# A change to a kernel

A Trainium2 kernel in raw Bass. Each change is traced through the code before it is run; then its result is given, and at the end why.

## The inputs

From the reference program:

~~~python
D_MODEL = 2048
BATCH = 1
SEQ = 256
DEPTH = 1
CHUNK = 64
EPS = 1e-6
ATTN_HEADS = 16
ATTN_KV_HEADS = 2
ATTN_HEAD_DIM = 64
ATTN_GROUP = ATTN_HEADS // ATTN_KV_HEADS
ATTN_WIDTH = ATTN_HEADS * ATTN_HEAD_DIM
ATTN_KV_WIDTH = ATTN_KV_HEADS * ATTN_HEAD_DIM
WINDOW = 128
WINDOW_CHUNKS = WINDOW // CHUNK
HG_WIDTH = D_MODEL - ATTN_WIDTH
HG_EXPAND = 128
HG_HEADS = HG_WIDTH // HG_EXPAND
HG_KEY_DIM = HG_EXPAND
HG_VAL_DIM = HG_WIDTH // HG_HEADS
HG_KEY_WIDTH = HG_HEADS * HG_KEY_DIM
D_MIX = ATTN_WIDTH + HG_WIDTH
D_FF = 5632
CONV_WIDTH = 3
SPLIT_SIZES = (ATTN_WIDTH, ATTN_KV_WIDTH, ATTN_KV_WIDTH, HG_KEY_WIDTH, HG_KEY_WIDTH, HG_WIDTH, HG_WIDTH)
SPLIT_POINTS = tuple(int(s) for s in np.cumsum(SPLIT_SIZES)[:-1])
D_IN_PROJ = int(sum(SPLIT_SIZES))
kernel_name = "hybrid_swa_hgrn2_convffn"
_drawn_inputs = setup_inputs
def setup_inputs(seed: int = 0) -> dict:
    key = jax.random.key(seed)
    ks = jax.random.split(key, 16)
    nrm = jax.random.normal
    return {
        "x": nrm(ks[0], (BATCH, SEQ, D_MODEL), jnp.float32),
        "attn_norm": 1.0 + 0.02 * nrm(ks[1], (DEPTH, D_MODEL), jnp.float32),
        "w_in": nrm(ks[2], (DEPTH, D_MODEL, D_IN_PROJ), jnp.float32) * D_MODEL ** -0.5,
        "q_norm": 1.0 + 0.02 * nrm(ks[3], (DEPTH, ATTN_HEAD_DIM), jnp.float32),
        "k_norm": 1.0 + 0.02 * nrm(ks[4], (DEPTH, ATTN_HEAD_DIM), jnp.float32),
        "attn_sinks": 0.5 * nrm(ks[5], (DEPTH, ATTN_HEADS), jnp.float32),
        "hg_lb_logits": 0.5 * nrm(ks[6], (DEPTH + 1, HG_KEY_WIDTH), jnp.float32),
        "hg_norm": 1.0 + 0.02 * nrm(ks[7], (DEPTH, HG_VAL_DIM), jnp.float32),
        "w_out": nrm(ks[8], (DEPTH, D_MIX, D_MODEL), jnp.float32) * D_MIX ** -0.5,
        "ffn_norm": 1.0 + 0.02 * nrm(ks[9], (DEPTH, D_MODEL), jnp.float32),
        "w_ffn_up": nrm(ks[10], (DEPTH, D_MODEL, 2 * D_FF), jnp.float32) * D_MODEL ** -0.5,
        "ffn_conv_w": nrm(ks[11], (DEPTH, CONV_WIDTH, 2 * D_FF), jnp.float32) * CONV_WIDTH ** -0.5,
        "ffn_conv_b": 0.01 * nrm(ks[12], (DEPTH, 2 * D_FF), jnp.float32),
        "w_ffn_down": nrm(ks[13], (DEPTH, D_FF, D_MODEL), jnp.float32) * D_FF ** -0.5,
    }
def setup_inputs(seed=0):
    import zlib
    import numpy as np
    out = dict(_drawn_inputs(seed))
    spreads = {}
    factors = {'attn_norm': 3.967,
     'q_norm': 8.0,
     'k_norm': 8.0,
     'attn_sinks': 8.0,
     'hg_norm': 6.236,
     'ffn_norm': 11.593,
     'ffn_conv_b': 24.499}
    for name, (base, spread) in spreads.items():
        noise = np.random.default_rng([zlib.crc32(name.encode()), seed]).standard_normal(out[name].shape)
        drawn = base * np.exp(spread * noise) if base else spread * noise
        out[name] = __import__('jax').numpy.asarray(drawn.astype(out[name].dtype))
    for name, factor in factors.items():
        out[name] = (out[name] * factor).astype(out[name].dtype)
    return out
~~~

## The kernel

This version passes the check below. Parts that the changes do not touch are left out, as marked.

~~~python
import concourse.bass as bass
from concourse import mybir
from contextlib import ExitStack
F32 = mybir.dt.float32
F32R = mybir.dt.float32r
I32 = mybir.dt.int32
ACT = mybir.ActivationFunctionType
ALU = mybir.AluOpType
AX = mybir.AxisListType.X
P = 128
D_MODEL, SEQ, CHUNK = 2048, 256, 64
EPS = 1e-6
HEADS, KV_HEADS, HEAD_DIM = 16, 2, 64
HG_HEADS, HG_DIM = 8, 128
D_FF, CONV = 5632, 3
# ... lines 16 to 22 left out
GC = 256
# ... lines 24 to 37 left out
UP_GROUPS = D_FF // GC
UP_PAIRS = D_FF // GT
OUT_GROUPS = D_MODEL // GT
# ... lines 41 to 44 left out
QUADS_OUT = KT // 8
Q_OUT = Q_F0 + 4 * PAIRS
Q_UP = Q_OUT + QUADS_OUT * OUT_GROUPS
Q_DOWN = Q_UP + 2 * UP_GROUPS
# ... lines 49 to 84 left out
G_DOWN = G_UP + 2 * UP_GROUPS
# ... lines 86 to 91 left out
def hybrid_layer(nc, x, attn_norm, w_in, q_norm, k_norm, sinks, lb_logits, hg_norm, w_out,
                 ffn_norm, w_up, conv_w, conv_b, w_down, out):
    ctx = ExitStack()
    with ctx:
# ... lines 96 to 236 left out
        units_used = sem("units_used")
# ... lines 238 to 282 left out
        u_cleared, tap2, tap1, tap0 = sem("u_cleared"), sem("tap2"), sem("tap1"), sem("tap0")
# ... lines 284 to 289 left out
        down_loaded = {piece: [sem(f"down_loaded_{piece}{n}") for n in range(SLOTS)] for piece in "ab"}
        third_sum_loaded = [sem(f"third_sum_loaded{n}") for n in range(SMALL_SLOT)]
        four_loaded = {piece: [sem(f"four_loaded_{piece}{n}") for n in range(SMALL_SLOT)] for piece in "ab"}
# ... lines 293 to 347 left out
        def pieces_of(q):
            return "abc" if is_seven(*divmod(q, QUADRUPLES)) else "ab"
# ... lines 350 to 374 left out
        def slot_of(q, piece, as_lo):
            if SLOT_OF[q] == SMALL_SLOT:
                return slot3["ab".index(piece)][as_lo][:, :, :]
# ... lines 378 to 425 left out
        def _(sp):
# ... lines 427 to 474 left out
            def load_wide(n, ab):
                for half in range(2):
                    for i in range(RING):
                        load_unit(n * 4 + Q_UP + 2 * ab + half, i, w_up_v, 8 * half + 2 * i, 2, n * GT + ab * D_FF, GT)
            with sp.Fori(0, UP_PAIRS - 1) as n:
                for ab in range(2):
                    load_wide(n, ab)
            load_wide(UP_PAIRS - 1, 0)
            for half in range(2):
                load_channels(Q_DOWN - 2 + half, w_up_v, D_FF + (UP_GROUPS - 2 + half) * GC)
            def fetch_sums(pair):
                if pair == 0:
                    sp.wait_ge(gated_lo, UP_GROUPS)
# ... lines 488 to 499 left out
            def load_old(q):
                for r, piece in enumerate("ab"):
# ... lines 502 to 505 left out
            def wait_for_slot(q, piece):
# ... lines 507 to 509 left out
                elif SLOT_OF[q] == 2:
                    wait_until_used(sp, LAST_OLD - {"a": 3, "b": 1, "c": 0}[piece])
                elif SLOT_OF[q] == SMALL_SLOT and piece == "b":
# ... lines 513 to 528 left out
            def load_four(pair, at):
                q = q_of(pair, at)
                for r, piece in enumerate("ab"):
# ... lines 532 to 625 left out
        def _(act):
# ... lines 627 to 714 left out
            def copy_halves(quad, n, banks):
# ... lines 716 to 718 left out
                elif n <= Q_GROUPS:
# ... lines 720 to 822 left out
            def g_slot(j, quad):
                for i in range(RING):
                    make_hi(quad + 1, i)
            def f_slot_of_next(j, quad, last=False):
                act.wait_ge(units_used, (quad + 1) * RING)
                for t in range(TT):
                    done = act.activation(V[:, t, :], bank_ig[j][t][:, OF_I], ACT.Identity, scale=ss[:, t:t + 1])
                done.then_inc(v_made, 1)
                act.wait_ge(silu_q, j + 1)
                act.wait_ge(negated, 1)
                for t in range(TT):
                    done = act.activation(SG[:, t * GC:(t + 1) * GC], bank_ig[j][t][:, OF_G], ACT.Exp,
                                          scale=neg_ss[:, t:t + 1])
                done.then_inc(sg_exp, 1)
                make_hi(quad + 1, 0)
                sigmoid_rest(j * 3 + 2)
                make_hi(quad + 1, 1)
                act.wait_ge(o_made, j + 1)
                for n in range(TT * 2):
                    done = act.activation(SQ[:, n * P:(n + 1) * P], bank_o[:, n * P:(n + 1) * P], ACT.Square,
                                          accum_out=o_ss[:, n:n + 1])
                done.then_inc(o_squared, 1)
                act.wait_ge(o_squared, j + 1)
                act.activation(o_ss[:, :], o_ss[:, :], ACT.Ln, scale=1.0 / HG_DIM, bias=eps[:, :])\
                    .then_inc(o_ln, 1)
                act.wait_ge(o_ln, j + 1)
                act.activation(o_ss[:, :], o_ss[:, :], ACT.Exp, scale=-0.5).then_inc(o_rs, 1)
                make_hi(quad + 1, 2)
                if not last:
                    copy_halves(quad, Q_GROUPS + 2 * j + 2, banks_f[j + 1])
                make_hi(quad + 1, 3)
            q_slot(0, Q_F0 + 1, attention_ends=True)
            for j in range(PAIRS - 1):
                i_slot(j, j * 4 + Q_F0 + 2)
                g_slot(j, j * 4 + Q_F0 + 3)
                f_slot_of_next(j, j * 4 + Q_F0 + 4)
                q_slot(j + 1, j * 4 + Q_F0 + 5)
            i_slot(PAIRS - 1, Q_OUT - 2)
            g_slot(PAIRS - 1, Q_OUT - 1)
            f_slot_of_next(PAIRS - 1, Q_OUT, last=True)
            hg_mix_hi(PAIRS - 1)
            def second_norm(n):
                act.wait_ge(groups_evacuated, G_OUT + n + 1 + BANK_PAIRS)
                c = slice(n * GT, (n + 1) * GT)
                for t in range(TT):
                    second_hi_round(n, t, (CHUNKS + n) * TT + t, bank[4 + t])
                for t in range(TT):
                    act.activation(squares[:, t, c], xt[:, t, c], ACT.Square,
                                   accum_out=ss_part[:, t, n:n + 1]).then_inc(x_squared, 1)
                act.dma_start(parked_v[:, :, c], xt[:, :, c]).then_inc(x2_parked, 16)
            for i in range(RING):
                make_hi(Q_OUT + 2, i)
            for n in range(1, OUT_GROUPS):
                make_hi(Q_OUT + 2 * n + 1, 0)
                second_norm(n - 1)
                for i in range(1, RING):
                    make_hi(Q_OUT + 2 * n + 1, i)
                for i in range(RING):
                    make_hi(Q_OUT + 2 * n + 2, i)
            make_hi(Q_UP + 1, 0)
            second_norm(OUT_GROUPS - 1)
            make_hi(Q_UP + 1, 1)
            act.wait_ge(x_summed, 2)
            for t in range(TT):
                inverse_rms(t, TT + t)
            act.preload_act_table_set("silu_and_others")
            make_hi(Q_UP + 1, 2)
            spread_row(1)
            make_hi(Q_UP + 1, 3)
            for i in range(RING):
                make_hi(Q_UP + 2, i)
            def last_tap(work, c_tile, ab, g):
                act.wait_ge(groups_evacuated, work + BANK_PAIRS + G_UP + 1)
                for c in range(2):
                    col = g * 2 + ab * (N_CONV // 2) + c
                    act.activation(C[:, c_tile, c, :], U[:, c, 2:SEQ + 2], ACT.Identity,
                                   scale=cols[:, col + conv_col(2):col + conv_col(2) + 1],
                                   bias=cols[:, col + C_BIAS:col + C_BIAS + 1]).then_inc(tap2, 1)
            def some_hi(quad, units):
                for i in units:
# ... lines 903 to 920 stand in the diff
                act.wait_ge(ab_made, g + 1 + FREE)
                act.copy(gated[:, g * 2:g * 2 + 2, 0:SEQ], C[:, 1, :, :]).then_inc(gated_hi, 1)
                some_hi(quad, [3])
            def hi_of_sums(g):
                blocks = C[:, 1, :, :].rearrange("p c (t m) -> p (c t) m", t=TT)
                if g == 7:
                    act.wait_ge(x2_parked, 16 * OUT_GROUPS)
                if g > RESIDENT_SUMS:
                    act.wait_ge(sum_parked, 16 * (g - RESIDENT_SUMS))
                act.wait_ge(s_made, g + 1)
                act.copy(gated[:, 2 * g, P:2 * P], blocks[:, 0, :])
                act.copy(s_tiles[g][0][:, :, :], blocks[:, 1:4, :]).then_inc(s_rounded, 1)
            def park_sums(g):
                act.wait_ge(s_split, g + 1)
                act.dma_start(sums_in_dram_v[:, g - RESIDENT_SUMS, :, :], at_the_end.bitcast(F32))\
                    .then_inc(sum_parked, 16)
            for n in range(UP_PAIRS):
                for g in (2 * n, 2 * n + 1):
                    a_work(g, 2 * n + g)
                    if g - 1 in range(RESIDENT_SUMS, SEVENS) and g % 2 == 0:
                        park_sums(g - 1)
                for g in (2 * n, 2 * n + 1):
                    if g == UP_GROUPS - 1:
                        act.wait_ge(sum_parked, 16 * PARKED_SUMS)
                    b_work(g, 2 * n + g + 2)
                    if g - 1 in range(RESIDENT_SUMS, SEVENS) and g % 2 == 1:
                        park_sums(g - 1)
                    if g < SEVENS:
                        hi_of_sums(g)
            def hi_of(pair, at):
                q = q_of(pair, at)
                for piece in pieces_of(q):
                    if piece == "c":
                        act.wait_ge(sums_of_block_made, seven_of(pair, at) + 1)
                    else:
                        wait_for_down(act, q, piece)
                    if q == OLD_RING:
                        act.wait_ge(units_split, {"a": LAST_OLD - 3, "b": LAST_OLD - 1, "c": LAST_OLD}[piece] + 1 + RING)
                    elif q == OLD_RING + 1:
                        act.wait_ge(units_split, LAST_OLD + 1 + RING)
                        wait_until_used(act, {"a": LAST_OLD - 3, "b": LAST_OLD - 2, "c": LAST_OLD - 1}[piece])
                    else:
                        wait_until_used(act, hi_piece_before(q, piece))
                    act.copy(hi_slot(q, piece), raw_of(q, piece)).then_inc(units_hi, 1)
                    if (q, piece) in MERGE_BEHIND:
                        copy_partial(MERGE_BEHIND.index((q, piece)))
            def copy_partial(pair):
                wait_until_used(act, piece_number(q_of(pair, SEVEN_AT[pair][-1]), "c"))
                act.copy(partial, bank_p1(pair)[:, :]).then_inc(partial_copied, 1)
            for pair in range(COLUMN_PAIRS):
                for at in range(QUADRUPLES):
                    if q_of(pair, at) >= OLD_RING:
                        hi_of(pair, at)
                    if pair == 1 and at == 1:
                        act.wait_ge(out_added, 4)
                        act.dma_start(out_v[:, :, out_both(0)], x2[:, :, :]).then_inc(stored, 16)
            for n, (b, t) in enumerate(LAST_BANKS[:-1]):
                act.wait_ge(out_added, 4 + n + 1)
                act.dma_start(out_v[:, t, out_columns(1, b)], x2[:, t, b * GT:(b + 1) * GT]).then_inc(stored, 16)
            for n, half in enumerate((FIRST_HALF, SECOND_HALF)):
                c = out_columns(1, 1)
                act.wait_ge(out_added, 8 + n)
                act.dma_start(out_v[:, 1, c.start + half.start:c.start + half.stop],
                              x2[:, 1, GT + half.start:GT + half.stop]).then_inc(stored, 16)
            act.wait_ge(stored, 16 * (1 + len(LAST_BANKS) + 1))
        @block.vector
        def _(dve):
            def make_lo(quad, i):
                dve.wait_ge(units_hi, quad * RING + i + 1)
                dve.tensor_tensor(w_lo[:, i, :], raw[:, i, :], w_hi[:, i, :].bitcast(F32), ALU.subtract)\
                    .then_inc(units_split, 1)
            def evacuate(banks, n, units, dst):
                dve.wait_ge(units_used, units + RING)
                b0, b1 = banks
                dve.tensor_reduce(dst[:, 0, :], b0[:, :].rearrange("p (h t) -> p t h", h=2), AX, ALU.add)
                dve.tensor_reduce(dst[:, 1, :], b1[:, :].rearrange("p (h t) -> p t h", h=2), AX, ALU.add)\
                    .then_inc(u_summed, 1)
                dve.wait_ge(u_summed, n + 1)
                dve.tensor_tensor(dst, dst, x_rms_row[:, :].rearrange("p (c t) -> p c t", c=1)
                                  .broadcast_to([P, 2, SEQ]), ALU.mult).then_inc(groups_evacuated, 1)
# ... lines 1001 to 1296 left out
                    dve.sem_inc(st_turn, 1)
                    dve.copy_predicated(
                        st_right,
                        level_mask[:, l, :, :].rearrange("p t c -> p (t c)").bitcast(I32)
                        .rearrange("p (n w) -> p n w", w=w),
                        banks[b][:, at:at + P].rearrange("p (n w) -> p n w", w=w)).then_inc(st_written, 1)
                dve.wait_ge(st_written, (n + 1) * NL)
                dve.sem_inc(st_turn, 1)
                dve.copy_predicated(st, block_mask[:, :, :].rearrange("p t c -> p (t c)").bitcast(I32),
                                    banks[1][:, WITHIN:WITHIN + TT * P]).then_inc(st_made, 1)
            def g_slot(j, quad):
                make_lo(quad + 1, 0)
                make_lo(quad + 1, 1)
                gather_scores(j, 0)
                make_lo(quad + 1, 2)
                gather_scores(j, 1)
                make_lo(quad + 1, 3)
            def f_slot_of_next(j, quad, last=False):
                clamp(j * 3 + 2)
                make_lo(quad + 1, 0)
                dve.wait_ge(sg_made, j * 3 + 3)
                for t in range(TT):
                    last_of = dve.scalar_tensor_tensor(GE[:, t, :], bank_ig[j][t][:, OF_G], ss[:, t:t + 1],
                                                       SG[:, t * GC:(t + 1) * GC], ALU.mult, ALU.mult)
                last_of.then_inc(silu_g, 1)
                make_lo(quad + 1, 1)
                dve.wait_ge(o_rs, j + 1)
                dve.wait_ge(silu_g, j + 1)
                for t in range(TT):
                    for h in range(2):
                        n = t * 2 + h
                        last_of = dve.scalar_tensor_tensor(OG[:, t, h, :], bank_o[:, n * P:(n + 1) * P],
                                                           o_ss[:, n:n + 1], GE[:, t, h * P:(h + 1) * P],
                                                           ALU.mult, ALU.mult)
                last_of.then_inc(o_gated, 1)
                make_lo(quad + 1, 2)
                if not last:
                    take_halves(Q_GROUPS + 2 * j + 2, banks_f[j + 1], SG[:, :].rearrange("p (a t) -> p a t", a=2))
                make_lo(quad + 1, 3)
            q_slot(0, Q_F0 + 1, attention_ends=True)
            for j in range(PAIRS - 1):
                i_slot(j, j * 4 + Q_F0 + 2)
                g_slot(j, j * 4 + Q_F0 + 3)
                f_slot_of_next(j, j * 4 + Q_F0 + 4)
                q_slot(j + 1, j * 4 + Q_F0 + 5)
            i_slot(PAIRS - 1, Q_OUT - 2)
            g_slot(PAIRS - 1, Q_OUT - 1)
            f_slot_of_next(PAIRS - 1, Q_OUT, last=True)
            hg_mix_lo(PAIRS - 1)
            def add_to_x(group, units, n):
                dve.wait_ge(units_used, units + RING)
                c = bass.ds(n * GT, GT)
                for t in range(TT):
                    last = dve.tensor_tensor(xt[:, t, c], xt[:, t, c], pair_of(group)[t][:, :], ALU.add)
                last.then_inc(groups_evacuated, 1)
            def second_norm(n):
                for t in range(TT):
                    second_lo_round(n, t, (CHUNKS + n) * TT + t, bank[4 + t])
            for i in range(RING):
                make_lo(Q_OUT + 2, i)
            for n in range(1, OUT_GROUPS):
                add_to_x(G_OUT + n - 1, (Q_OUT + n * QUADS_OUT) * RING, n - 1)
                make_lo(Q_OUT + 2 * n + 1, 0)
                second_norm(n - 1)
                for i in range(1, RING):
                    make_lo(Q_OUT + 2 * n + 1, i)
                for i in range(RING):
                    make_lo(Q_OUT + 2 * n + 2, i)
            add_to_x(G_UP - 1, Q_UP * RING, OUT_GROUPS - 1)
            dve.memset(U[:, :, 0:2], 0.0).then_inc(u_cleared, 1)
            make_lo(Q_UP + 1, 0)
            second_norm(OUT_GROUPS - 1)
            dve.wait_ge(x_squared, 2 * TT + TT * OUT_GROUPS)
            dve.tensor_reduce(ss[:, :], ss_part[:, :, :], AX, ALU.add).then_inc(x_summed, 1)
            for i in range(1, RING):
                make_lo(Q_UP + 1, i)
            for i in range(RING):
                make_lo(Q_UP + 2, i)
            dve.wait_ge(row_made, 2)
            def some_lo(quad, units):
# ... lines 1377 to 1387 stand in the diff
                        dve.wait_ge(before, work * 2 + c + 1)
# ... lines 1389 to 1401 stand in the diff
                b = C[:, 1, :, :].rearrange("p c t -> p (c t)")
                dve.tensor_tensor(b, a, b, ALU.mult).then_inc(ab_made, 1)
                some_lo(quad, [2])
                dve.wait_ge(gated_hi, g + 1)
                dve.tensor_tensor(gated[:, g * 2:g * 2 + 2, SEQ:2 * SEQ], C[:, 1, :, :],
                                  gated[:, g * 2:g * 2 + 2, 0:SEQ].bitcast(F32), ALU.subtract)\
                    .then_inc(gated_lo, 1)
                if g < SEVENS:
                    sums_of_activations(g)
                some_lo(quad, [3])
            def sums_of_activations(g):
                blocks = C[:, 1, :, :].rearrange("p c (t m) -> p (c t) m", t=TT)
                a11, a21, a12, a22 = [blocks[:, n, :] for n in range(4)]
                dve.wait_ge(gated_lo, g + 1)
                dve.tensor_tensor(a22, a21, a22, ALU.subtract).then_inc(summed_step, 1)
                dve.wait_ge(summed_step, 3 * g + 1)
                dve.tensor_tensor(a21, a11, a21, ALU.subtract).then_inc(summed_step, 1)
                dve.wait_ge(summed_step, 3 * g + 2)
                dve.tensor_tensor(a11, a22, a11, ALU.subtract).then_inc(summed_step, 1)
                dve.wait_ge(summed_step, 3 * g + 3)
                dve.tensor_tensor(a12, a11, a12, ALU.add).then_inc(s_made, 1)
            def lo_of_sums(g):
                blocks = C[:, 1, :, :].rearrange("p c (t m) -> p (c t) m", t=TT)
                dve.wait_ge(s_rounded, g + 1)
                dve.tensor_tensor(gated[:, 2 * g, SEQ + P:2 * SEQ], blocks[:, 0, :],
                                  gated[:, 2 * g, P:2 * P].bitcast(F32), ALU.subtract)
                dve.tensor_tensor(s_tiles[g][1][:, :, :], blocks[:, 1:4, :],
                                  s_tiles[g][0][:, :, :].bitcast(F32), ALU.subtract).then_inc(s_split, 1)
            for n in range(UP_PAIRS):
                for g in (2 * n, 2 * n + 1):
                    a_work(g, 2 * n + g)
                for g in (2 * n, 2 * n + 1):
                    b_work(g, 2 * n + g + 2)
                    if g < SEVENS:
                        lo_of_sums(g)
            c0, c1 = slice(0, GT), slice(GT, 2 * GT)
            def free_the_banks(pair):
                wait_until_used(dve, piece_number(q_of(pair, SEVEN_AT[pair][-1]), "c"))
                dve.wait_ge(x2_back, 16 * 4 * (pair + 1))
                dve.tensor_tensor(x2[:, 0, c0], x2[:, 0, c0], bank_q5(pair)[:, :], ALU.add)
                dve.tensor_tensor(x2[:, 1, c0], x2[:, 1, c0], bank_q5(pair)[:, :], ALU.add).then_inc(banks_merged, 1)
                dve.wait_ge(partial_copied, pair + 1)
                dve.tensor_tensor(x2[:, 0, c1], x2[:, 0, c1], bank_p1(pair)[:, :], ALU.add).then_inc(banks_merged, 1)
                dve.tensor_tensor(partial, partial, bank_p6(pair)[:, :], ALU.add).then_inc(banks_merged, 1)
                dve.wait_ge(banks_merged, 4 * pair + 3)
                dve.tensor_tensor(partial_of_p7, partial, bank_p7(pair)[:, :], ALU.add).then_inc(banks_merged, 1)
            def rest_of_merge(pair):
                dve.wait_ge(banks_merged, 4 * pair + 4)
                dve.tensor_tensor(x2[:, 0, c0], x2[:, 0, c0], partial, ALU.subtract)
                dve.tensor_tensor(x2[:, 1, c1], x2[:, 1, c1], partial_of_p7, ALU.add)
                dve.tensor_tensor(x2[:, 1, c0], x2[:, 1, c0], partial_of_p7, ALU.subtract).then_inc(merged, 1)
            def split(q, piece):
                dve.wait_ge(units_hi, piece_number(q, piece) + 1)
                dve.tensor_tensor(lo_slot(q, piece), raw_of(q, piece), hi_slot(q, piece).bitcast(F32),
                                  ALU.subtract).then_inc(units_split, 1)
            def sums_of_weights(pair, at):
                q = q_of(pair, at)
                b12, b22, sum_2 = [raw_of(q, "b")[:, m, :] for m in range(3)]
                sum_3, sum_4 = [raw_of(q, "c")[:, m, :] for m in range(2)]
                wait_for_down(dve, q, "b")
                if third_sum_in_dram(q):
                    dve.wait_ge(third_sum_loaded[SLOT_OF[q]], third_sums_loaded(q))
                else:
                    before = raw_piece_before(q, "c")
                    if before is not None:
                        wait_until_used(dve, before)
                    elif SLOT_OF[q] == 2:
                        wait_until_used(dve, LAST_OLD)
                    dve.tensor_tensor(sum_3, sum_2, b12, ALU.subtract)
                dve.tensor_tensor(sum_4, sum_2, b22, ALU.add).then_inc(sums_of_block_made, 1)
            def lo_of(pair, at):
                q = q_of(pair, at)
                for piece in pieces_of(q):
                    if piece == "b" and is_seven(pair, at):
                        sums_of_weights(pair, at)
                        dve.wait_ge(sums_of_block_made, seven_of(pair, at) + 1)
                    split(q, piece)
                    if (q, piece) == ADDED_BEHIND:
                        add_last(0)
                    if (q, piece) in MERGE_BEHIND:
# ... lines 1482 to 1505 left out
        def _(pe):
# ... lines 1507 to 1511 left out
            def turn_x(n, t):
# ... lines 1513 to 1517 left out
                elif n == 0:
# ... lines 1519 to 1567 left out
            def first_wide(half, i, banks, in_the_middle=None):
                pe.wait_ge(units_split, (Q_UP + half) * RING + i + 1 + RING)
# ... lines 1570 to 1902 left out
            for half in range(2):
                quad_wide(Q_UP + 2 + half, half, banks_up[1])
            with pe.Fori(1, UP_PAIRS - 1) as n:
                for ab in range(2):
                    pe.wait_ge(groups_evacuated, n * 4 + 2 * ab + G_UP)
                    for half in range(2):
                        quad_wide(n * 4 + 2 * ab + half + Q_UP, half, banks_up[ab])
# ... lines 1910 to 1926 left out
            def four(pair, at):
                q = q_of(pair, at)
                for r, piece in enumerate("ab"):
# ... lines 1930 to 1939 left out
            def last_by_banks(pair):
                at = QUADRUPLES - 1
                q = q_of(pair, at)
                def add(n, r, c=slice(0, GT), dst=None, start=False):
                    b, t = LAST_BANKS[n]
                    piece = "ab"[r]
# ... lines 1946 to 1980 left out
            for pair in range(COLUMN_PAIRS):
                for at in range(QUADRUPLES):
# ... lines 1983 to 1989 left out
                    if pair == 0 and at == QUADRUPLES - 1:
                        pe.wait_ge(gated_lo, UP_GROUPS)
# ... lines 1992 to 1995 left out
                    elif is_seven(pair, at):
# ... lines 1997 to 2020 left out
~~~

## The check

Each version is built for the chip and then run in the instruction-level simulator with its race detector on. The run must end, and the outputs must be finite and agree with the reference within bounds. A version can fail by a data race, a semaphore race, a deadlock, NaN or inf, wrong values, a read of memory that it has not written, or a refusal by the build. The simulator fills memory that was never written with NaN and refuses most reads of bytes that still belong to an earlier tile. The race detector takes semaphore waits and drains, with what follows from them, as order. Queue order serves between TensorE's matmuls and transposes, except in the row-tile case below; on another engine it does not order a compute instruction's write after an earlier compute instruction's read, whatever the distance. It also counts as data races, when nothing orders them, two engines on one PSUM bank and 32-partition quadrant, reads included; two matmuls from different row tiles of one tiling mode into one bank and quadrant; and two Pool instructions in which different Q7 cores both read or both write the same 16 partitions, the cores being counted from each operand's start partition. A wait on an engine's compute instruction covers its earlier compute instructions. Most reads of SBUF or PSUM bytes last written under another tensor's name are refused, padding included.

## Change 1, to the kernel above

~~~diff
--- before.py
+++ after.py
@@ -903,18 +903,20 @@
                     if quad < Q_DOWN + 2:
                         make_hi(quad, i)
             def a_work(g, work):
-                quad = work + Q_UP + 3
-                some_hi(quad, [0])
+                last = g == UP_GROUPS - 1
+                quad = work + Q_UP + 3 - last
+                some_hi(quad, [2] if last else [0])
                 if g > 1:
                     act.wait_ge(ab_made, g - 1 + FREE)
                 last_tap(work, 2 * (g % 2), 0, g)
-                some_hi(quad, [1])
+                some_hi(quad, [3] if last else [1])
                 act.wait_ge(tap0, work * 2 + 2)
                 a = C[:, 2 * (g % 2), :, :].rearrange("p c t -> p (c t)")
                 act.activation(a, a, ACT.Silu).then_inc(silu_a, 1)
-                some_hi(quad, [2, 3])
+                if g < UP_GROUPS - 2:
+                    some_hi(quad, [2, 3])
             def b_work(g, work):
-                quad = work + Q_UP + 3
+                quad = work + Q_UP + 3 - (g >= UP_GROUPS - 2)
                 some_hi(quad, [0])
                 last_tap(work, 1, 1, g)
                 some_hi(quad, [1, 2])
@@ -1377,11 +1379,11 @@
                 for i in units:
                     if quad < Q_DOWN + 2:
                         make_lo(quad, i)
-            def taps(work, c_tile, ab, g, quad):
+            def taps(work, c_tile, ab, g, quad, ahead, behind):
                 dst = U[:, :, 2:SEQ + 2]
                 last_narrow = ab == 1 and g == UP_GROUPS - 2
                 evacuate(banks_up[ab][g % 2], work, (Q_UP + 2 * (work // 2) + 2 - last_narrow) * RING, dst)
-                some_lo(quad, [0])
+                some_lo(quad, ahead)
                 for tap, before, after in ((1, tap2, tap1), (0, tap1, tap0)):
                     for c in range(2):
                         col = g * 2 + ab * (N_CONV // 2) + c + conv_col(tap)
@@ -1389,13 +1391,20 @@
                         dve.scalar_tensor_tensor(C[:, c_tile, c, :], U[:, c, tap:tap + SEQ],
                                                  cols[:, col:col + 1], C[:, c_tile, c, :],
                                                  ALU.mult, ALU.add).then_inc(after, 1)
-                some_lo(quad, [1])
+                some_lo(quad, behind)
             def a_work(g, work):
-                taps(work, 2 * (g % 2), 0, g, work + Q_UP + 3)
-                some_lo(work + Q_UP + 3, [2, 3])
+                if g == UP_GROUPS - 1:
+                    dve.wait_ge(tap0, work * 2)
+                    taps(work, 2 * (g % 2), 0, g, work + Q_UP + 2, [1, 2, 3], [])
+                elif g == UP_GROUPS - 2:
+                    taps(work, 2 * (g % 2), 0, g, work + Q_UP + 3, [0], [])
+                else:
+                    taps(work, 2 * (g % 2), 0, g, work + Q_UP + 3, [0], [1, 2, 3])
             def b_work(g, work):
-                quad = work + Q_UP + 3
-                taps(work, 1, 1, g, quad)
+                quad = work + Q_UP + 3 - (g >= UP_GROUPS - 2)
+                if g == UP_GROUPS - 2:
+                    dve.wait_ge(tap0, work * 2)
+                taps(work, 1, 1, g, quad, [0], [1])
                 dve.wait_ge(silu_a, g + 1)
                 dve.wait_ge(tap0, work * 2 + 2)
                 a = C[:, 2 * (g % 2), :, :].rearrange("p c t -> p (c t)")
~~~

### Trace

1. The diff, in order.
 - ACT `a_work`: for g = 21 the quad drops by one, units [2] and [3] replace [0] and [1]. The trailing [2, 3] stays only for g < 20.
 - ACT `b_work`: the quad drops by one for g >= 20.
 - DVE `taps`: gains lists `ahead` and `behind`, which place the `make_lo` calls.
 - DVE `a_work`: three cases; g = 21 gains `dve.wait_ge(tap0, work * 2)`.
 - DVE `b_work`: the quad drops by one for g >= 20; g = 20 gains the same kind of wait.
 - Touched: raw, w_hi, w_lo, U, C, banks_up; semaphores units_hi, units_split, tap0. No new buffer or shape.

2. Constants. UP_GROUPS = 5632 // 256 = 22. The calls `a_work(g, 2 * n + g)` and `b_work(g, 2 * n + g + 2)` show four works per pair, so UP_PAIRS is 11 and work runs 0 to 43. Q_DOWN = Q_UP + 44, so units are made for quads below Q_UP + 46. `first_wide` waits on `(Q_UP + half) * RING + i + 1 + RING`, and `units_split` starts at RING, so make index X feeds PE quad X. Makes 42 and 43 (relative to Q_UP) feed the narrow quads 42 and 43 (`Q_DOWN - 2 + half`), make 44 feeds Q_DOWN, and make 45 feeds Q_DOWN + 1.

3. ACT coverage. Work 0 (g = 0) gives quad 3: [0], [1], [2, 3], as before. Work 18 (n = 4, b, g = 8) gives quad 21, as before. Work 39 (b, g = 19) gives quad 42, all four units. Last pair:
 - work 40 (a20): quad 43, [0], [1].
 - work 41 (a21): quad 41 + 3 - 1 = 43, [2], [3].
 - work 42 (b20): quad 44, [0], [1, 2], [3].
 - work 43 (b21): quad 45, the same four.
 Each unit of 43, 44 and 45 is made once, in order. The old code made 43, 44, 45 in works 40, 41, 42 and skipped 46. The running count in units_hi is kept.

4. DVE coverage. For g < 20 the a case is [0] ahead and [1, 2, 3] behind, which is the old [0], [1], [2, 3]. Last pair: a20 does 43:[0]; a21 uses work + Q_UP + 2 = 43 and does [1, 2, 3]; b20 does 44 as [0], [1], [2], [3]; b21 does 45 likewise. The order agrees with ACT, so `units_hi >= quad * RING + i + 1` names the intended increment each time.

5. Does any evacuation now wait on a unit made too late? `evacuate` waits for units_used at (Q_UP + 2 * (work // 2) + 2 - last_narrow) * 4 + 4.
 - Works 40 and 41: (Q_UP + 42) * 4 + 4, quad 41 used, needing make 41, complete after work 38.
 - Work 42: last_narrow, (Q_UP + 43) * 4 + 4, quad 42 used, needing make 42, completed in work 39 on both engines.
 - Work 43: (Q_UP + 44) * 4 + 4, quad 43 used, needing make 43, completed in a21.
 The units are always one work ahead of the need.

6. Could a21 lock up, with three `make_lo` calls before the taps? DVE does evacuation 41, then lo 43:1, 43:2 and 43:3, then waits for tap2. ACT does hi 43:2, then `last_tap(41)`, which waits for ab_made of g = 19 and evacuation 41, then hi 43:3, and only then waits on tap0 >= 84. The third lo needs hi 43:3, which sits before ACT's tap0 wait. Evacuation 41 precedes the lo calls on DVE. No cycle.

7. b20: ACT does hi 44:0, `last_tap(42)`, hi 44:1 and 44:2, the ab_made wait, the gated copy, hi 44:3. DVE does evacuation 42, lo 0, taps, lo 1, the product (ab_made), lo 2, the gated_hi wait, gated_lo, lo 3. hi 44:2 comes before ACT's ab_made wait; lo 3 comes after gated_lo and needs only hi 3. b21 has the same shape with quad 45, and DVE releases nothing late that ACT needs earlier.

8. What waits went with the removed block? Evacuation writes U with `tensor_reduce`, while the previous work's taps read U on DVE. A DVE queue does not order that write after the read. In the old a_work the order came indirectly: ACT's [2, 3] followed `act.wait_ge(tap0, work * 2 + 2)`, and DVE's lo 2 and 3 waited on those units.
 With [2, 3] gone from a20, is evacuation 41 ordered after tap0 of work 40? The added wait is tap0 >= 41 * 2 = 82, and work 40's second tap0 brings the count to 40 * 2 + 2 = 82. It stands ahead of `taps`, so it covers both c trips and the earlier tap1 reads.
 For evacuation 42 after a21, whose lo units also precede ACT's tap0 wait: b20 waits on tap0 >= 84, which is work 41's last. Evacuation 43 follows b20's own `dve.wait_ge(tap0, work * 2 + 2)`. All three are closed, and the numbering is that of the existing tap0 waits.

9. ACT's reads of U in `last_tap` against the next evacuation: `dve.wait_ge(before, work * 2 + c + 1)` on tap2 still precedes the taps of each work. That order survives.

10. C tiles. `last_tap(41)` writes C[:, 2] behind `act.wait_ge(ab_made, g - 1 + FREE)`, unchanged. C[:, 1] is rewritten in b21 after the groups_evacuated wait of work 43; that evacuation follows gated_lo of g = 20 on DVE, which itself waited for ACT's gated_hi copy. The wait covers both reads.

11. w_hi and w_lo reuse. The body of `make_hi` is left out, but its arguments and order are kept. lo follows units_hi of the same unit, so it inherits what hi waits for.

12. Now gated_lo = 22 is raised before lo 45:3, where formerly all of make 45 was behind it. Does a consumer of gated_lo depend on that? SP's `fetch_sums` waits for `gated_lo, UP_GROUPS`; its destinations are left out and are not guessed. The printed users of the old ring name it directly, among them `units_split` at LAST_OLD values in `hi_of`, and `wait_until_used(sp, LAST_OLD - ...)`. Loading quad Q_DOWN + 1 formerly had to precede b20's hi 45:0, before gated_lo 21 and 22, so a later make cannot place that load behind `fetch_sums`.

13. PSUM: PE quad Q_DOWN needs make 44, whose lo now comes after evacuation 42 on DVE. PE therefore starts the down product after evacuation 42, a stronger order than before. Narrow quads 42 and 43 keep their guards, which are left out.

14. Operands: every changed instruction keeps its form, and the booleans subtract as 0 or 1. Nothing new to refuse.

15. Weighing. Unit order, counts and dependency directions all hold through the last pair. The riskiest access is evacuation 41 and 42 writing U behind DVE's own tap reads; `dve.wait_ge(tap0, work * 2)` closes it in both places. The residual doubt is the unseen code that relies on gated_lo. The forecast is that the version passes.

Verdict before the run: it passes the check (chance of passing: 89 in 100).

### Result

The version passed the check.

## Why change 1 passed

A near version failed with a data race:

~~~text
RaceCondition: Single-core race (core 0)
WRITE(U_58) without proper synchronization with prior op READ(U_58) which is DVE instruction #1164, but this WRITE is only synchronized with DVE instructions through #1163.
Prior Instruction I-5484 : DVE TensorScalarPtr wait:S[tap1]>=83 out=[dt.float32@C_59_set+1024:[[1536, 128], [1, 256]]] in=[dt.float32@U_58_set:[[516, 128], [1, 256]], dt.float32@cols_set+181:[[407, 128], [1, 1]], dt.float32@C_59_set+1024:[[1536, 128], [1, 256]]] op0=AluOpType.mult reverse0=False op1=AluOpType.add reverse1=False apply_transpose=False is_tensor_scalar_addr=False is_scalar_tensor_tensor=True is_tensor_tensor_scan=False negate_second_output=False  update:S[tap0]++1
[cut]
~~~

From that version to this one:

~~~diff
--- before.py
+++ after.py
@@ -1403,4 +1403,6 @@
             def b_work(g, work):
                 quad = work + Q_UP + 3 - (g >= UP_GROUPS - 2)
+                if g == UP_GROUPS - 2:
+                    dve.wait_ge(tap0, work * 2)
                 taps(work, 1, 1, g, quad, [0], [1])
                 dve.wait_ge(silu_a, g + 1)
~~~

The weakest place is U. `evacuate` writes it with `tensor_reduce`, while the previous work's taps, also on DVE, may still be reading it. By the check's stated rule, queue order there does not order a write after an earlier read.

In the kernel before the change, ACT made units `[2, 3]` after `act.wait_ge(tap0, work * 2 + 2)`. DVE's `make_lo` of those units waited for `units_hi`, so the next evacuation followed both tap-0 reads.

For g = 21 the change makes units 2 and 3 before ACT's tap0 wait. DVE splits them ahead of its own taps, with `behind` empty. In b20, `dve.wait_ge(tap0, work * 2)` with work = 42 asks for 84, the count after work 41's second tap-0 instruction.

The near version lacks just that wait and its `if`. Its message names the read that waits for `S[tap1]>=83`, which is 41 * 2 + 0 + 1: work 41, c = 0. Its output at C+1024 is tile 2. The unordered write to U is work 42's evacuation. It is ordered only through #1163, tap 1 of c = 1, which the second tap-0 read had waited for.

The a21 line does the same after a20 with 82; removing it was not run.

On a chip. No chip run of this version is shown, and a pass in the simulator leaves that open.

The trace in hindsight. The forecast was right. Step 8 decided it: it named the removed order through units 2 and 3, and recounted 82 and 84 against tap0. The near run confirms the 84 case.

Step 5 has one false phrase, "The units are always one work ahead of the need": work 41 needs make 41, finished in work 38, three works ahead. Its conclusion stands.

Steps 11, 12 and 13 rested partly on left-out lines: the `make_hi` body, the `fetch_sums` destinations and the narrow-quad guards. The pass settles for the simulator the doubt about gated_lo rising before lo 45:3.

To carry over. When work is moved ahead of a wait on another engine, check whether a later write on the first engine was ordered after its own earlier reads only through that moved work, and count the replacement wait for each changed trip.
